# Two-layer transformer trunk with attention, gated mixing and routed experts

A Trainium2 kernel in Tile, and a series of changes to it. Each change is traced through the code, then its result is given.

The kernel runs 256 tokens of width 2048, as two tiles of 128, through an even layer (attention and pooling mixer, feed-forward) and an odd layer (spatial gating, top-2 routing over eight experts). Most weights arrive by DMA from the sync queue into `raw` tiles, and `split` turns each into a rounded part `wh` on ScalarE and a remainder `wl` on VectorE; `mm3` then adds three products per chunk into an `acc` bank. Many activations live in `unit` tiles, one tag shared by the inputs, gains, mixer outputs, token copies and gathered expert inputs. The residual stays in `self.h`, and pools such as `sgu`, `ffn` and `moe` are opened on the right side of SBUF as their stage begins. Data dependencies and slot releases order the engines, and `after` adds a few scheduling edges.

## The inputs

The reference program's inputs, by name, type and shape:

~~~text
x: float32 [1, 256, 2048]
even_w_in: float32 [1, 2048, 4096]
even_pool_w: float32 [1, 4, 256, 256]
even_pool_scale: float32 [1, 1024]
even_w_out: float32 [1, 2048, 2048]
even_ln1_g: float32 [1, 2048]
even_ln1_b: float32 [1, 2048]
even_ffn_w_gu: float32 [1, 2048, 11264]
even_ffn_w_down: float32 [1, 5632, 2048]
even_ln2_g: float32 [1, 2048]
even_ln2_b: float32 [1, 2048]
odd_w_in: float32 [1, 2048, 4096]
odd_sgu_ln_g: float32 [1, 2048]
odd_sgu_ln_b: float32 [1, 2048]
odd_sgu_w: float32 [1, 8, 128, 128]
odd_sgu_b: float32 [1, 8, 128]
odd_w_out: float32 [1, 2048, 2048]
odd_ln1_g: float32 [1, 2048]
odd_ln1_b: float32 [1, 2048]
odd_router: float32 [1, 2048, 8]
odd_moe_w_gu: float32 [1, 8, 2048, 2816]
odd_moe_w_down: float32 [1, 8, 1408, 2048]
odd_ln2_g: float32 [1, 2048]
odd_ln2_b: float32 [1, 2048]
~~~

## The kernel

This version passes the check below.

~~~python
import math
from contextlib import ExitStack
import numpy as np
import concourse.bass as bass
import concourse.tile as tile
from concourse import mybir
F32 = mybir.dt.float32
F32R = mybir.dt.float32r
BF16 = mybir.dt.bfloat16
I32 = mybir.dt.int32
AF = mybir.ActivationFunctionType
ALU = mybir.AluOpType
AX = mybir.AxisListType
P = 128
D = 2048
KC = D // P
NT = 2
CB = 512
NCB = D // CB
WINDOWS = (2, 4, 8, 16)
NEXP = 8
FF_BLOCKS = 5632 // CB
EXP_W = (512, 512, 384)
EXP_KC = 1408 // P
ALPHA = 4.0 ** 0.25
EPS = 1e-5
RSQRT_MAGIC = float(0x5F3759DF)
C_IDENT = 0
C_LT = 128
C_ONE = 256
C_IOTA1 = 384
C_IOTA8 = 512
C_MAIN = 520
C_NSUF = C_MAIN
C_NONE = C_NSUF + 128
C_NEG = C_NONE + 128
C_BAND = C_NEG + 128
C_ALL = C_BAND + 4 * 384
def make_consts():
    c = np.zeros((P, C_ALL), np.float32)
    i = np.arange(P)
    c[:, C_IDENT:C_IDENT + P] = np.eye(P)
    c[:, C_NSUF:C_NSUF + P] = np.where(i[:, None] >= i[None, :], -1.0, 0.0)
    c[:, C_NONE:C_NONE + P] = -1.0
    c[:, C_NEG:C_NEG + P] = np.where(i[:, None] >= i[None, :], -1e30, 0.0)
    c[:, C_LT:C_LT + P] = i[:, None] < i[None, :]
    c[:, C_ONE:C_ONE + P] = 1.0
    c[:, C_IOTA1:C_IOTA1 + P] = i[None, :] + 1
    c[:, C_IOTA8:C_IOTA8 + NEXP] = np.arange(NEXP)[None, :] - NEXP
    pos = np.arange(2 * P)
    for g, w in enumerate(WINDOWS):
        cnt = np.minimum(pos + 1, w).astype(np.float32)
        s, t = pos[:, None], pos[None, :]
        m = np.where((s <= t) & (s > t - w), np.float32(1.0) / cnt[None, :], np.float32(0.0))
        m = (m - np.eye(2 * P, dtype=np.float32)).astype(np.float32)
        o = C_BAND + g * 384
        c[:, o:o + 256] = m[:P]
        c[:, o + 256:o + 384] = m[P:, P:]
    return c
class Trunk:
    def __init__(self, ctx, tc, i, out):
        self.ctx, self.tc, self.nc, self.i, self.out = ctx, tc, tc.nc, i, out
    def pool(self, name, bufs=1, side=None, space=None):
        kw = {} if space is None else {"space": space}
        return self.tc.tile_pool(name=name, bufs=bufs, side=side, **kw)
    def acc(self):
        return self.pacc.tile([P, CB], F32, tag="acc", name="acc")
    def ps(self):
        return self.pps.tile([P, CB], F32, tag="ps", name="ps")
    def unit(self, name, dt=F32R, shape=None):
        return self.punit.tile(shape or [P, 8, P], dt, tag="unit", name=name)
    def after(self, ins, fence):
        if fence is not None:
            self.tc.add_manual_dep(ins.ins, fence.ins.name, mybir.DependencyInfo(
                mybir.DependencyClass.NoSync, mybir.DependencyReason.DATA), reason="order")
    def load_raw(self, src, kc, w, parts=1, tiles=None):
        src = src.rearrange("p (k n) -> p k n", k=kc)
        if tiles is None:
            raw = self.praw.tile([P, kc, w], F32, tag="raw", name="raw")
            tiles = [raw[:, q:q + kc // parts, :] for q in range(0, kc, kc // parts)]
        step = kc // len(tiles)
        for q, r in enumerate(tiles):
            self.nc.sync.dma_start(r, src[:, q * step:(q + 1) * step, :])
        return tiles
    def split(self, tiles, kc, w):
        nc = self.nc
        fence = self.fences.pop(0) if self.fences else None
        wh = self.pw.tile([P, kc, w], F32R, tag="wh", name="wh")
        wl = self.pw.tile([P, kc, w], F32R, tag="wl", name="wl")
        step = kc // len(tiles)
        for q, raw in enumerate(tiles):
            qs = slice(q * step, (q + 1) * step)
            self.after(nc.scalar.copy(wh[:, qs, :], raw), fence)
            self.after(nc.vector.tensor_tensor(wl[:, qs, :], raw, wh[:, qs, :].bitcast(F32), ALU.subtract), fence)
        return wh, wl
    def load_split(self, src, kc, w, parts=1):
        return self.split(self.load_raw(src, kc, w, parts), kc, w)
    def mm3(self, acc, xh, xl, wh, wl, first, last):
        mm = self.nc.tensor.matmul
        mm(acc, xh, wh, start=first, stop=False)
        mm(acc, xh, wl, start=False, stop=False)
        mm(acc, xl, wh, start=False, stop=last)
    def blocks(self, groups, lhs, tiles, w=CB):
        accs = {t: self.acc() for t in tiles}
        n = sum(g[2] for g in groups)
        k0 = 0
        for wh, wl, kc in groups:
            for t in tiles:
                for j in range(kc):
                    k = k0 + j
                    xh, xl = lhs(k, t)
                    self.mm3(accs[t][:, :w], xh, xl, wh[:, j, :], wl[:, j, :], k == 0, k == n - 1)
            k0 += kc
        return accs
    def block(self, groups, lhs, t, w=CB):
        return self.blocks(groups, lhs, [t], w)[t]
    def split_evac(self, src, hi, lo):
        self.nc.scalar.copy(hi, src)
        return self.nc.vector.tensor_tensor(lo, src, hi.bitcast(F32), ALU.subtract)
    def transpose4(self, src, n=4):
        ps = self.ps()
        for j in range(n):
            self.nc.tensor.transpose(ps[:, j * P:(j + 1) * P], src[:, j * P:(j + 1) * P], self.ident)
        return ps
    def load_gb(self, g, b):
        res = []
        for v in (g, b):
            cols = []
            for half in range(2):
                r = self.unit("gb", F32, [P, 1024])
                self.nc.sync.dma_start(r, v[half * 1024:(half + 1) * 1024].partition_broadcast(P))
                cols += [r[:, :CB], r[:, CB:]]
            res.append(cols)
        return res
    def stats_tile(self):
        return self.psm.tile([P, NCB, 6], F32, tag="stats", name="stats", bufs=4)
    def rstd(self, stats):
        nc, s = self.nc, self.psm
        mv = s.tile([P, 2], F32, tag="mv", name="mv", bufs=4)
        nc.vector.bn_aggr(mv, stats)
        v = s.tile([P, 1], F32, tag="lnv", name="lnv", bufs=4)
        y = s.tile([P, 1], F32, tag="lny", name="lny", bufs=4)
        q = s.tile([P, 1], F32, tag="lnq", name="lnq", bufs=4)
        nc.vector.tensor_scalar(v, mv[:, 1:2], EPS, None, ALU.add)
        nc.vector.tensor_scalar(y.bitcast(I32), v.bitcast(I32), -0.5, RSQRT_MAGIC, ALU.mult, ALU.add)
        for _ in range(3):
            nc.vector.scalar_tensor_tensor(q, y, v, y, ALU.mult, ALU.mult)
            nc.vector.tensor_scalar(q, q, -0.5, 1.5, ALU.mult, ALU.add)
            self.last = nc.vector.tensor_tensor(y, y, q, ALU.mult)
        return mv[:, 0:1], y
    def nmr(self, mean, rstd):
        r = self.psm.tile([P, 1], F32, tag="nmr", name="nmr", bufs=4)
        self.nc.vector.scalar_tensor_tensor(r, mean, -1.0, rstd, ALU.mult, ALU.mult)
        return r
    def ln_apply(self, x, mean, rstd, G, B, out=None):
        v = self.nc.vector
        v.scalar_tensor_tensor(x, x, mean, G, ALU.subtract, ALU.mult)
        v.scalar_tensor_tensor(x if out is None else out, x, rstd, B, ALU.mult, ALU.add)
    def add_stats(self, t, n, acc, stats, first):
        nc = self.nc
        hs = self.h[t][:, n * CB:(n + 1) * CB]
        if first:
            nc.vector.scalar_tensor_tensor(hs, hs, ALPHA, acc, ALU.mult, ALU.add)
        else:
            nc.vector.tensor_tensor(hs, hs, acc, ALU.add)
        if stats is not None:
            nc.vector.bn_stats(stats[:, n, :], hs)
    def ln_to_lhs(self, t, stats, which, xT):
        nc = self.nc
        mean, rstd = self.rstd(stats)
        self.fences += [self.last] * (1 if t == 0 else 7)
        gc, bc = self.lncols[:, 2 * which, :], self.lncols[:, 2 * which + 1, :]
        for half in range(2):
            xh = self.unit("xh")
            xl = self.unit("xl")
            for q in range(2):
                n = half * 2 + q
                hs = self.h[t][:, n * CB:(n + 1) * CB]
                nc.vector.tensor_scalar(hs, hs, mean, rstd, ALU.subtract, ALU.mult)
                ps = self.transpose4(hs).rearrange("p (c t) -> p c t", c=4)
                f = self.pln.tile([P, 4, P], F32, tag="lnT", name="lnT")
                for j in range(4):
                    c = n * 4 + j
                    nc.scalar.activation(f[:, j, :], ps[:, j, :], AF.Identity, bias=bc[:, c:c + 1],
                                         scale=gc[:, c:c + 1])
                self.split_evac(f, xh[:, q * 4:q * 4 + 4, :], xl[:, q * 4:q * 4 + 4, :])
            xT[t, half] = (xh, xl)
    def finish_h(self, G, B):
        v = self.nc.vector
        def piece(t, n, fence):
            hs = self.h[t][:, n * CB:(n + 1) * CB]
            self.after(v.tensor_tensor(hs, hs, G[n], ALU.mult), fence)
            v.tensor_tensor(hs, hs, B[n], ALU.add)
        self.todo = [(t, n, piece) for n in range(NCB) for t in range(NT)]
    def flush(self, fence, k=2):
        for _ in range(min(k, len(self.todo))):
            t, n, piece = self.todo.pop(0)
            piece(t, n, fence)
    @staticmethod
    def lhs_of(xT):
        def lhs(k, t):
            xh, xl = xT[t, k // 8]
            return xh[:, k % 8, :], xl[:, k % 8, :]
        return lhs
    def even_mixer(self):
        nc, i = self.nc, self.i
        xT = {}
        first = []
        def load_x(t, half):
            xh, xl = self.unit("x0h"), self.unit("x0l")
            raw = self.praw.tile([P, 8, P], F32, tag="raw", name="xraw")
            nc.sync.dma_start(raw, i["xT"][t, half].rearrange("p (k n) -> p k n", k=8))
            for q in range(2):
                qs = slice(q * 4, q * 4 + 4)
                self.split_evac(raw[:, qs, :], xh[:, qs, :], xl[:, qs, :])
            xT[t, half] = (xh, xl)
        for kg in range(4):
            if kg % 2 == 0:
                load_x(0, kg // 2)
            first.append((*self.load_split(i["even_w_in"][0, kg], 4, CB, parts=2 if kg == 0 else 1), 4))
            if kg % 2 == 0:
                load_x(1, kg // 2)
        self.load_consts()
        lhs = self.lhs_of(xT)
        with self.pool("att", side="right") as pa:
            self.pa = pa
            self.ca = pa.tile([P, C_ALL - C_MAIN], F32, tag="ca", name="ca", bufs=1)
            self.band = self.ca[:, C_BAND - C_MAIN:]
            self.nsuf = self.ca[:, 0:P]
            self.none = self.ca[:, P:2 * P]
            self.poolw = pa.tile([P, 4, 2, 256], F32, tag="poolw", name="poolw", bufs=1)
            self.pscale = pa.tile([P, 8], F32, tag="pscale", name="pscale", bufs=1)
            self.negm = pa.tile([P, P], BF16, tag="negm", name="negm", bufs=1)
            self.identb = pa.tile([P, P], BF16, tag="identb", name="identb", bufs=1)
            self.mixA = None
            self.mixP = None
            v = {}
            qk = {}
            for n in range(8):
                groups = first if n == 0 else [
                    (*self.load_split(i["even_w_in"][n, kg], 4, CB), 4) for kg in range(4)]
                if n == 2:
                    nc.sync.dma_start(self.ca, i["consts"][:, C_MAIN:C_ALL])
                    nc.vector.tensor_copy(self.negm, self.ca[:, 2 * P:3 * P])
                    nc.vector.tensor_copy(self.identb, self.ident)
                    nc.sync.dma_start(self.poolw, i["even_pool_w"].rearrange("p (g c d) -> p g c d", g=4, c=2))
                    nc.sync.dma_start(self.pscale, i["even_pool_scale"])
                if n == 0:
                    for t in range(NT):
                        v[t] = self.unit("v", F32, [P, 1024])
                if 2 <= n < 6:
                    qk[n] = self.unit("qkT", F32, [P, 4, 2 * P])
                if n == 6:
                    self.p = {}
                both = self.blocks(groups, lhs, range(NT)) if n == 0 else None
                for t in range(NT):
                    acc = both[t] if n == 0 else self.block(groups, lhs, t)
                    if n < 2:
                        nc.scalar.copy(v[t][:, n * CB:(n + 1) * CB], acc)
                    elif n < 6:
                        tok = pa.tile([P, CB], F32, tag="tok", name="tok", bufs=2)
                        nc.scalar.mul(tok, acc, 1.0 / math.sqrt(P) if n % 2 == 0 else 1.0)
                        ps = self.transpose4(tok).rearrange("p (c t) -> p c t", c=4)
                        nc.vector.tensor_copy(qk[n][:, :, t * P:(t + 1) * P], ps)
                    else:
                        p = pa.tile([P, CB], F32, tag="p", name="p", bufs=3)
                        nc.scalar.copy(p, acc)
                        self.p[t] = p
                        self.pool_mixer(n - 6, t)
                if n in (3, 5):
                    self.attention((n - 3) // 2, qk[n - 1], qk[n], v)
        mixA, mixP = self.mixA, self.mixP
        def mlhs(k, t):
            m = mixA if k < 8 else mixP
            return m[t][0][:, k % 8, :], m[t][1][:, k % 8, :]
        return mlhs
    def attention(self, half, qT, kT, v):
        nc, pa = self.nc, self.pa
        if self.mixA is None:
            self.mixA = {t: (self.unit("mAh"), self.unit("mAl")) for t in range(NT)}
        W = 3 * P
        for hl in range(4):
            head = half * 4 + hl
            Z = self.ps()
            mm = nc.tensor.matmul
            mm(Z[:, 0:256], kT[:, hl, 0:P], qT[:, hl, :], start=True, stop=False, skip_group_check=True)
            mm(Z[:, 256:W], kT[:, hl, P:], qT[:, hl, P:], start=False, stop=False, skip_group_check=True)
            mm(Z[:, 0:P], self.identb, self.negm, start=False, stop=False, skip_group_check=True)
            mm(Z[:, 256:W], self.identb, self.negm, start=False, stop=False, skip_group_check=True)
            L = pa.tile([P, W], F32, tag="attL", name="attL", bufs=2)
            nc.scalar.activation(L, Z[:, :W], AF.Abs)
            nc.scalar.activation(L, L, AF.Exp, scale=-1.0)
            nc.scalar.activation(L, L, AF.Ln, bias=1.0)
            nc.vector.scalar_tensor_tensor(L, Z[:, :W], 0.0, L, ALU.max, ALU.add)
            mm(Z[:, :W], self.nsuf, L, start=False, stop=False, skip_group_check=True)
            mm(Z[:, P:256], self.none, L[:, 256:W], start=False, stop=True, skip_group_check=True)
            a = pa.tile([P, W], F32, tag="atta", name="atta", bufs=2)
            nc.scalar.activation(a, Z[:, :W], AF.Exp)
            O = self.ps()
            hs = slice(head * P, (head + 1) * P)
            mm(O[:, 0:256], v[0][:, hs], a[:, 0:256], start=True, stop=False, skip_group_check=True)
            mm(O[:, P:256], v[1][:, hs], a[:, 256:W], start=False, stop=True, skip_group_check=True)
            for t in range(NT):
                hi, lo = self.mixA[t]
                self.split_evac(O[:, t * P:(t + 1) * P], hi[:, head, :], lo[:, head, :])
    def pool_mixer(self, n, t):
        nc, pa = self.nc, self.pa
        mm = nc.tensor.matmul
        if self.mixP is None:
            self.mixP = {}
        if t not in self.mixP:
            self.mixP[t] = (self.unit("mPh"), self.unit("mPl"))
        hi, lo = self.mixP[t]
        for gl in range(2):
            g = n * 2 + gl
            bo = g * 384
            ps = self.ps()
            for c in range(2):
                cs = slice(gl * 256 + c * P, gl * 256 + (c + 1) * P)
                o = ps[:, c * P:(c + 1) * P]
                if t == 0:
                    mm(o, self.p[0][:, cs], self.band[:, bo:bo + P], start=c == 0, stop=True, skip_group_check=True)
                else:
                    mm(o, self.p[0][:, cs], self.band[:, bo + P:bo + 256], start=c == 0, stop=False,
                       skip_group_check=True)
                    mm(o, self.p[1][:, cs], self.band[:, bo + 256:bo + 384], start=False, stop=True,
                       skip_group_check=True)
            dT = pa.tile([P, 2, P], F32, tag="dT", name="dT", bufs=2)
            nc.scalar.copy(dT, ps[:, 0:256].rearrange("p (c t) -> p c t", c=2))
            y = self.ps()
            for d in range(2):
                for c in range(2):
                    mm(y[:, d * P:(d + 1) * P], self.poolw[:, g, c, d * P:(d + 1) * P], dT[:, c, :],
                       start=d == 0 and c == 0, stop=c == 1, skip_group_check=True)
            for d in range(2):
                ch = g * 2 + d
                sc = self.pscale[:, ch:ch + 1]
                ys = y[:, d * P:(d + 1) * P]
                nc.scalar.mul(hi[:, ch, :], ys, sc)
                nc.vector.scalar_tensor_tensor(lo[:, ch, :], ys, sc, hi[:, ch, :].bitcast(F32),
                                               ALU.mult, ALU.subtract)
    def out_proj(self, w, lhs, g, b, router=None):
        stats = [self.stats_tile() for _ in range(NT)]
        for n in range(NCB):
            groups = [(*self.load_split(w[n, kg], 4, CB), 4) for kg in range(4)]
            if n == NCB - 1:
                G, B = self.load_gb(g, b)
                if router is not None:
                    self.load_ahead()
            for t in range(NT):
                acc = self.block(groups, lhs, t)
                self.add_stats(t, n, acc, stats[t], True)
                if router is not None:
                    if n > 0:
                        router(t, n - 1)
                    if n == NCB - 1:
                        router(t, n)
        return stats, G, B
    def ffn(self, xT, G, B):
        nc, i = self.nc, self.i
        lhs = self.lhs_of(xT)
        stats = [self.stats_tile() for _ in range(NT)]
        with self.pool("ffn", side="right") as pf:
            def gate_up(j):
                accs = {}
                hT = {}
                for u in range(2):
                    groups = [(*self.load_split(i["even_ffn_gu"][j, u, kg], 4, CB), 4) for kg in range(4)]
                    for t in range(NT):
                        accs[u, t] = self.block(groups, lhs, t)
                        if j == 1 or (j == 0 and u == 1):
                            self.flush(self.lo_ins)
                        if u == 1:
                            hT[t] = self.swiglu(pf, accs[0, t], accs[1, t], CB, 4, "f")
                return hT
            def down(j, hT, last):
                groups = [(*self.load_split(i["even_ffn_down"][j, n], 4, CB), 4) for n in range(NCB)]
                order = [(t, n) for t in range(NT) for n in range(NCB)] if last else \
                        [(t, n) for n in range(NCB) for t in range(NT)]
                G = B = None
                if last:
                    G, B = self.load_gb(i["even_ln2_g"], i["even_ln2_b"])
                for t, n in order:
                    acc = self.block([groups[n]], lambda k, t: (hT[t][0][:, k, :], hT[t][1][:, k, :]), t)
                    self.add_stats(t, n, acc, stats[t] if last else None, j == 0)
                return G, B
            prev = None
            self.finish_h(G, B)
            self.lo_ins = None
            for j in range(FF_BLOCKS):
                hT = gate_up(j)
                if prev is not None:
                    down(j - 1, prev, False)
                prev = hT
            G, B = down(FF_BLOCKS - 1, prev, True)
        return stats, G, B
    def swiglu(self, pf, gate, up, w, nch, tag):
        nc = self.nc
        s = self.pln.tile([P, CB], F32, tag="lnT", name="silu")
        nc.scalar.activation(s[:, :w], gate[:, :w], AF.Silu)
        nc.vector.tensor_tensor(s[:, :w], s[:, :w], up[:, :w], ALU.mult)
        ps = self.transpose4(s, nch)
        hi = pf.tile([P, 4, P], F32R, tag="hTh", name="hTh", bufs=4)
        lo = pf.tile([P, 4, P], F32R, tag="hTl", name="hTl", bufs=4)
        pv = ps[:, :w].rearrange("p (c t) -> p c t", c=nch)
        self.lo_ins = self.split_evac(pv, hi[:, :nch, :], lo[:, :nch, :])
        return hi, lo
    def sgu(self, xT, G0, B0):
        nc, i = self.nc, self.i
        lhs = self.lhs_of(xT)
        mix = {}
        with self.pool("sgu", side="right") as pg:
            wT = pg.tile([P, 8, P], F32, tag="sguw", name="sguw", bufs=1)
            bB = pg.tile([P, 8, P], F32, tag="sgub", name="sgub", bufs=1)
            v = {(t, hf): pg.tile([P, 1024], F32, tag="sguv", name="sguv", bufs=4)
                 for t in range(NT) for hf in range(2)}
            mT = {}
            self.finish_h(G0, B0)
            stats = [self.stats_tile() for _ in range(NT)]
            G = B = None
            for n in range(8):
                groups = [(*self.load_split(i["odd_w_in"][n, kg], 4, CB), 4) for kg in range(4)]
                if n == 1:
                    nc.sync.dma_start(wT, i["odd_sgu_w"].rearrange("p (g t) -> p g t", g=8))
                    nc.sync.dma_start(bB.rearrange("p g t -> p (g t)"), i["odd_sgu_b"].partition_broadcast(P))
                    nc.gpsimd.affine_select(wT, wT, pattern=[[0, 8], [1, P]], compare_op=ALU.is_ge, fill=0.0,
                                            base=0, channel_multiplier=-1)
                if n == 3:
                    G, B = self.load_gb(i["odd_sgu_ln_g"], i["odd_sgu_ln_b"])
                for t in range(NT):
                    acc = self.block(groups, lhs, t)
                    if n < 4:
                        vs = v[t, n // 2][:, (n % 2) * CB:(n % 2 + 1) * CB]
                        nc.scalar.activation(vs, acc, AF.Gelu_apprx_tanh)
                        bs = nc.vector.bn_stats(stats[t][:, n, :], vs)
                        if n in (1, 2):
                            self.flush(bs)
                        if n == 3:
                            mean, rstd = self.rstd(stats[t])
                            for q in range(4):
                                vs = v[t, q // 2][:, (q % 2) * CB:(q % 2 + 1) * CB]
                                self.ln_apply(vs, mean, rstd, G[q], B[q])
                                ps = self.ps()
                                for j in range(4):
                                    c = q * 4 + j
                                    nc.tensor.matmul(ps[:, j * P:(j + 1) * P],
                                                     v[t, q // 2][:, (c % 8) * P:(c % 8 + 1) * P],
                                                     wT[:, c // 2, :], start=True, stop=True)
                                if q % 2 == 0:
                                    mT[t, q // 2] = self.unit("mT", F32)
                                nc.vector.tensor_tensor(
                                    mT[t, q // 2][:, (q % 2) * 4:(q % 2) * 4 + 4, :].rearrange(
                                        "p (g c) t -> p g c t", c=2),
                                    ps.rearrange("p (g c t) -> p g c t", g=2, c=2),
                                    bB[:, q * 2:q * 2 + 2, :].unsqueeze(2).to_broadcast([P, 2, 2, P]),
                                    ALU.add)
                    else:
                        q = n - 4
                        u = pg.tile([P, CB], F32, tag="sguu", name="sguu", bufs=2)
                        nc.scalar.activation(u, acc, AF.Gelu_apprx_tanh)
                        ps = self.transpose4(u).rearrange("p (c t) -> p c t", c=4)
                        m = self.pln.tile([P, 4, P], F32, tag="lnT", name="sgum")
                        cs = slice((q % 2) * 4, (q % 2) * 4 + 4)
                        nc.vector.tensor_tensor(m, ps, mT[t, q // 2][:, cs, :], ALU.mult)
                        if q % 2 == 0:
                            mix[t, q // 2] = (self.unit("mxh"), self.unit("mxl"))
                        hi, lo = mix[t, q // 2]
                        self.split_evac(m, hi[:, cs, :], lo[:, cs, :])
        return self.lhs_of(mix)
    def router_prep(self, pm):
        nc, i = self.nc, self.i
        self.gR = pm.tile([P, KC, NEXP], F32, tag="gR", name="gR", bufs=1)
        bR = pm.tile([P, KC, NEXP], F32, tag="bR", name="bR", bufs=1)
        cols = pm.tile([P, 2, KC], F32, tag="rcols", name="rcols", bufs=1)
        red = pm.tile([P, 2 * NEXP], F32, tag="rred", name="rred", bufs=1)
        self.rows = pm.tile([P, 2 * NEXP], F32, tag="rrows", name="rrows", bufs=1)
        nc.sync.dma_start(bR, i["odd_router"].rearrange("p (k e) -> p k e", k=KC))
        nc.sync.dma_start(cols, i["ln_cols"][:, 4 * KC:].rearrange("p (a c) -> p a c", a=2))
        for a, dst in ((0, self.gR), (1, bR)):
            nc.vector.tensor_tensor(dst, bR, cols[:, a, :].unsqueeze(2).to_broadcast([P, KC, NEXP]), ALU.mult)
            nc.vector.tensor_reduce(red[:, a * NEXP:(a + 1) * NEXP], dst.rearrange("p k e -> p e k"), AX.X, ALU.add)
        ps = self.ps()
        nc.tensor.matmul(ps[:, :2 * NEXP], self.c[:, C_ONE:C_ONE + P], red, start=True, stop=True)
        nc.vector.tensor_copy(self.rows, ps[:, :2 * NEXP])
        self.lg = self.acc()
    def router_step(self, t, n):
        nc = self.nc
        ps = self.transpose4(self.h[t][:, n * CB:(n + 1) * CB])
        rT = self.pln.tile([P, CB], F32, tag="lnT", name="rT")
        nc.scalar.copy(rT, ps)
        for j in range(4):
            k = n * 4 + j
            nc.tensor.matmul(self.lg[:, t * NEXP:(t + 1) * NEXP], rT[:, j * P:(j + 1) * P], self.gR[:, k, :],
                             start=k == 0 and t == 0, stop=k == KC - 1, skip_group_check=True)
    def load_ahead(self):
        self.ahead = []
        for u in range(2):
            for kg in range(4):
                n = u * 4 + kg
                tiles = None
                if 4 <= n < 7:
                    tiles = [self.unit("ahead", F32, [P, 2, CB]) for _ in range(2)]
                elif n == 7:
                    tiles = [self.pm.tile([P, 4, P], F32, tag="hTh", name="ahead", bufs=4).rearrange(
                        "p a b -> p (a b)").unsqueeze(1) for _ in range(4)]
                self.ahead.append(self.load_raw(self.i["odd_moe_gu"][0, u, kg], 4, CB, tiles=tiles))
        tiles = [self.pm.tile([P, 4, P], F32, tag="hTl", name="ahead", bufs=4).rearrange(
            "p a b -> p (a b)").unsqueeze(1) for _ in range(4)]
        self.ahead.append(self.load_raw(self.i["odd_moe_gu"][0, 2, 0], 4, CB, tiles=tiles))
    def moe(self, pm, stats, G, B):
        nc, tc, i = self.nc, self.tc, self.i
        xtok = {}
        sel, pos1, gg = {}, {}, {}
        mm = nc.tensor.matmul
        for t in range(NT):
            gg[t] = pm.tile([P, 2 * P], F32R, tag="gg", name="gg", bufs=2)
            nc.vector.tensor_copy(gg[t][:, :P], self.ident)
            nc.gpsimd.memset(gg[t][:, P:].bitcast(F32), 0.0)
        for t in range(NT):
            mean, rstd = self.rstd(stats[t])
            if t == 0:
                self.fences += [self.last]
            nmr = self.nmr(mean, rstd)
            lrow = pm.tile([P, NEXP], F32, tag="lrow", name="lrow", bufs=2)
            logits = pm.tile([P, NEXP], F32, tag="logits", name="logits", bufs=2)
            nc.vector.scalar_tensor_tensor(lrow, self.rows[:, :NEXP], nmr, self.rows[:, NEXP:],
                                           ALU.mult, ALU.add)
            nc.vector.scalar_tensor_tensor(logits, self.lg[:, t * NEXP:(t + 1) * NEXP], rstd, lrow,
                                           ALU.mult, ALU.add)
            sel[t], gates = self.top2(logits)
            if t == 1:
                self.fences += [self.last] * 3
            gv = gg[t][:, P:P + 2 * NEXP].rearrange("p (e s) -> p e s", s=2)
            nc.scalar.copy(gv[:, :, 0], gates)
            nc.vector.tensor_tensor(gv[:, :, 1], gates, gv[:, :, 0].bitcast(F32), ALU.subtract)
            pp = self.ps()
            mm(pp[:, :NEXP], self.c[:, C_LT:C_LT + P], sel[t], start=True, stop=t == 0)
            if t == 1:
                mm(pp[:, :NEXP], self.c[:, C_ONE:C_ONE + P], sel[0], start=False, stop=True)
            pos1[t] = pm.tile([P, NEXP], F32, tag="pos1", name="pos1", bufs=2)
            nc.vector.scalar_tensor_tensor(pos1[t], pp[:, :NEXP], 1.0, sel[t], ALU.add, ALU.mult)
            for half in range(2):
                xtok[t, half] = (self.unit("xth", shape=[P, 1024]), self.unit("xtl", shape=[P, 1024]))
            for n in range(NCB):
                hs = self.h[t][:, n * CB:(n + 1) * CB]
                if t:
                    nc.scalar.activation(hs, hs, AF.Identity, bias=nmr, scale=rstd)
                    nc.vector.tensor_tensor(hs, hs, G[n], ALU.mult)
                    nc.vector.tensor_tensor(hs, hs, B[n], ALU.add)
                else:
                    self.ln_apply(hs, mean, rstd, G[n], B[n])
                xh, xl = xtok[t, n // 2]
                cs = slice((n % 2) * CB, (n % 2 + 1) * CB)
                nc.scalar.copy(xh[:, cs], hs)
                nc.gpsimd.tensor_tensor(xl[:, cs], hs, xh[:, cs].bitcast(F32), ALU.subtract)
        cnt = self.ps()
        mm(cnt[:, :NEXP], self.c[:, C_ONE:C_ONE + P], sel[0], start=True, stop=False)
        mm(cnt[:, :NEXP], self.c[:, C_ONE:C_ONE + P], sel[1], start=False, stop=True)
        most = pm.tile([P, 1], I32, tag="most", name="most", bufs=1)
        nc.vector.tensor_reduce(most, cnt[:, :NEXP], AX.X, ALU.max)
        fstats = [self.stats_tile() for _ in range(NT)]
        gat = self.gather(xtok, [pos1[t][:, 0:2] for t in range(NT)], gg, 0, 0)
        for q in range(4):
            gat[3](q)
        for e in range(NEXP):
            cur = gat
            hT = self.expert_up(e, cur, e % 2)
            step = None
            if e % 2 and e + 1 < NEXP:
                gat = self.gather(xtok, [pos1[t][:, e + 1:e + 3] for t in range(NT)], gg, e + 1, 0)
                step = gat[3]
            self.expert_down(e, cur, e % 2, hT, e == 0, fstats if e == NEXP - 1 else None, step)
        G, B = self.load_gb(i["odd_ln2_g"], i["odd_ln2_b"])
        most_v = nc.values_load(most[0:1, 0:1], min_val=0, max_val=2 * P)
        with tc.If(most_v > P):
            pr = pm.tile([P, NT, NEXP], F32, tag="pr", name="pr", bufs=1)
            for t in range(NT):
                nc.vector.tensor_copy(pr[:, t, :], pos1[t])
            with tc.For_i(0, NEXP) as e:
                gat = self.gather(xtok, [pr[:, t, 0:1] for t in range(NT)], gg, 0, P, num=1)
                for q in range(4):
                    gat[3](q)
                hT = self.expert_up(e, gat, 0)
                self.expert_down(e, gat, 0, hT, False, None)
                sh = pm.tile([P, NT, 3 * NEXP], F32, tag="sh", name="sh", bufs=1)
                for t in range(NT):
                    gv = gg[t][:, P:P + 2 * NEXP]
                    nc.vector.tensor_copy(sh[:, t, :NEXP], pr[:, t, :])
                    nc.vector.tensor_copy(sh[:, t, NEXP:], gv.bitcast(F32))
                    nc.vector.tensor_copy(pr[:, t, 0:NEXP - 1], sh[:, t, 1:NEXP])
                    nc.vector.tensor_copy(gv[:, 0:2 * NEXP - 2], sh[:, t, NEXP + 2:3 * NEXP])
            for t in range(NT):
                for n in range(NCB):
                    nc.vector.bn_stats(fstats[t][:, n, :], self.h[t][:, n * CB:(n + 1) * CB])
        k = 0
        for t in range(NT):
            mean, rstd = self.rstd(fstats[t])
            nmr = self.nmr(mean, rstd)
            for n in range(NCB):
                hs = self.h[t][:, n * CB:(n + 1) * CB]
                if k % 3 == 2:
                    self.ln_apply(hs, mean, rstd, G[n], B[n])
                else:
                    nc.scalar.activation(hs, hs, AF.Identity, bias=nmr, scale=rstd)
                    nc.vector.tensor_tensor(hs, hs, G[n], ALU.mult)
                    nc.gpsimd.tensor_tensor(hs, hs, B[n], ALU.add)
                nc.sync.dma_start(self.out[t * P:(t + 1) * P, n * CB:(n + 1) * CB], hs)
                k += 1
    def top2(self, logits):
        nc, s = self.nc, self.pm
        vec = nc.vector
        def small(tag, w=NEXP):
            return s.tile([P, w], F32, tag=tag, name=tag, bufs=2)
        m8 = small("m8")
        vec.max(m8, logits)
        eq = small("eq")
        i8 = self.c[:, C_IOTA8:C_IOTA8 + NEXP]
        idx = small("idx", 1)
        ohs = []
        for r in range(2):
            if r == 0:
                vec.tensor_scalar(eq, logits, m8[:, 0:1], None, ALU.is_equal)
            else:
                vec.scalar_tensor_tensor(eq, logits, m8[:, 1:2], ohs[0], ALU.is_equal, ALU.is_gt)
            vec.tensor_tensor(eq, eq, i8, ALU.mult)
            vec.tensor_reduce(idx, eq, AX.X, ALU.min)
            oh = small(f"oh{r}")
            vec.tensor_scalar(oh, i8, idx, None, ALU.is_equal)
            ohs.append(oh)
        ex = small("ex", 1)
        w1 = small("w1", 1)
        w2 = small("w2", 1)
        vec.tensor_tensor(ex, m8[:, 1:2], m8[:, 0:1], ALU.subtract)
        nc.scalar.activation(ex, ex, AF.Exp)
        vec.tensor_scalar(w1, ex, 1.0, None, ALU.add)
        vec.reciprocal(w1, w1)
        vec.tensor_tensor(w2, ex, w1, ALU.mult)
        sel = small("sel")
        gates = small("gates")
        self.last = vec.tensor_tensor(sel, ohs[0], ohs[1], ALU.add)
        vec.tensor_scalar(gates, ohs[0], w1, None, ALU.mult)
        vec.scalar_tensor_tensor(gates, ohs[1], w2, gates, ALU.mult, ALU.add)
        return sel, gates
    def gather(self, xtok, pos, gg, e, offset, num=2):
        nc, pm = self.nc, self.pm
        mm = nc.tensor.matmul
        Dt = []
        for t in range(NT):
            d = pm.tile([P, 2, P], F32R, tag="Dt", name="Dt", bufs=2)[:, :num, :]
            for p in range(num):
                if offset:
                    nc.vector.tensor_scalar(d[:, p, :], self.iota1, float(offset), pos[t][:, p:p + 1],
                                            ALU.add, ALU.is_equal)
                else:
                    nc.vector.tensor_scalar(d[:, p, :], self.iota1, pos[t][:, p:p + 1], None, ALU.is_equal)
            Dt.append(d)
        xe = {}
        us = {}
        def quarter(q):
            for part in range(2):
                if q % (3 - num) == 0:
                    us[part] = self.unit("xe", shape=[P, (3 - num) * 4, num * P])
                u = us[part][:, q % (3 - num) * 4:q % (3 - num) * 4 + 4, :]
                for r in range(2):
                    ps = self.ps()
                    for j in range(2):
                        o = ps[:, j * num * P:(j + 1) * num * P]
                        c = q * 4 + r * 2 + j
                        cs = slice((c % 8) * P, (c % 8 + 1) * P)
                        for t in range(NT):
                            mm(o, xtok[t, c // 8][part][:, cs], Dt[t].rearrange("p a b -> p (a b)"),
                               start=j == 0 and t == 0, stop=t == 1, skip_group_check=True)
                    nc.scalar.copy(u[:, r * 2:r * 2 + 2, :],
                                   ps[:, :2 * num * P].rearrange("p (c t) -> p c t", c=2))
                xe[q, part] = u
        DTs, gss = [], []
        for p in range(num):
            ps = self.ps()
            for t in range(NT):
                mm(ps[:, t * 256:(t + 1) * 256], Dt[t][:, p, :], gg[t], start=t == 0, stop=True,
                   skip_group_check=True)
            DT = pm.tile([P, NT, P], F32R, tag="DT", name="DT", bufs=3)
            pv = ps.rearrange("p (a b) -> p a b", a=2)
            nc.scalar.copy(DT, pv[:, :, 0:P])
            gs = pm.tile([P, 1], F32, tag="gs", name="gs", bufs=4)
            nc.vector.tensor_reduce(gs, pv[:, :, P + 2 * (e + p):P + 2 * (e + p) + 2], AX.XY, ALU.add)
            DTs.append(DT)
            gss.append(gs)
        return xe, DTs, gss, quarter
    def expert_up(self, e, gat, p):
        i, pm = self.i, self.pm
        xe = gat[0]
        def lhs(k, t):
            ts = slice(p * P, (p + 1) * P)
            return xe[k // 4, 0][:, k % 4, ts], xe[k // 4, 1][:, k % 4, ts]
        hT = []
        for b, w in enumerate(EXP_W):
            accs = []
            for u in range(2):
                groups = []
                for kg in range(4):
                    if b < 2:
                        src = i["odd_moe_gu"][e, b * 2 + u, kg]
                    else:
                        src = i["odd_moe_gu2"][e, u, kg]
                    raw = self.ahead.pop(0) if self.ahead else self.load_raw(src, 4, w)
                    groups.append((*self.split(raw, 4, w), 4))
                accs.append(self.block(groups, lhs, 0, w))
            hT.append(self.swiglu(pm, accs[0], accs[1], w, w // P, "m"))
        return hT
    def expert_down(self, e, gat, p, hT, first, stats, step=None):
        nc, i, pm = self.nc, self.i, self.pm
        DT, gs = gat[1][p], gat[2][p]
        def lhs(k, t):
            return hT[k // 4][0][:, k % 4, :], hT[k // 4][1][:, k % 4, :]
        for n in range(NCB):
            if step is not None:
                step(n)
            groups = []
            for kg, kc in enumerate((4, 4, 3)):
                o = kg * 4 * CB * P
                src = i["odd_moe_down"][e, n][o:o + kc * CB * P].rearrange("(p m) -> p m", p=P)
                groups.append((*self.load_split(src, kc, CB), kc))
            acc = self.block(groups, lhs, 0)
            yh = pm.tile([P, CB], F32R, tag="yh", name="yh", bufs=2)
            yl = pm.tile([P, CB], F32R, tag="yl", name="yl", bufs=1)
            nc.scalar.mul(yh, acc, gs)
            nc.vector.scalar_tensor_tensor(yl, acc, gs, yh.bitcast(F32), ALU.mult, ALU.subtract)
            for t in range(NT):
                ps = self.ps()
                nc.tensor.matmul(ps, DT[:, t, :], yh, start=True, stop=False)
                nc.tensor.matmul(ps, DT[:, t, :], yl, start=False, stop=True)
                self.add_stats(t, n, ps, None if stats is None else stats[t], first)
    def load_consts(self):
        nc, i = self.nc, self.i
        nc.sync.dma_start(self.c, i["consts"][:, 0:C_MAIN])
        nc.sync.dma_start(self.lncols, i["ln_cols"][:, :4 * KC].rearrange("p (a c) -> p a c", a=4))
    def build(self):
        nc, ctx, i = self.nc, self.ctx, self.i
        e = ctx.enter_context
        pc = e(self.pool("const"))
        self.psm = e(self.pool("small"))
        self.pln = e(self.pool("ln", 2))
        self.praw = e(self.pool("raw", 4))
        self.pw = e(self.pool("w", 4))
        self.punit = e(self.pool("units", 18))
        self.pacc = e(self.pool("acc", 4, space=bass.MemoryType.PSUM))
        self.pps = e(self.pool("ps", 4, space=bass.MemoryType.PSUM))
        self.c = pc.tile([P, C_MAIN], F32, tag="c", name="c")
        self.fences = []
        self.lncols = pc.tile([P, 4, KC], F32, tag="lncols", name="lncols")
        self.ident = self.c[:, C_IDENT:C_IDENT + P]
        self.iota1 = self.c[:, C_IOTA1:C_IOTA1 + P]
        nc.scalar.preload_act_table_set("natural_log_exp_and_others")
        mlhs = self.even_mixer()
        ph = e(self.pool("h", side="right"))
        self.h = [ph.tile([P, D], F32, tag=f"h{t}", name=f"h{t}") for t in range(NT)]
        for t in range(NT):
            nc.sync.dma_start(self.h[t], i["x"][t * P:(t + 1) * P, :])
        stats, G, B = self.out_proj(i["even_w_out"], mlhs, i["even_ln1_g"], i["even_ln1_b"])
        xT = {}
        for t in range(NT):
            self.ln_to_lhs(t, stats[t], 0, xT)
        stats, G, B = self.ffn(xT, G, B)
        xT = {}
        for t in range(NT):
            self.ln_to_lhs(t, stats[t], 1, xT)
        mlhs = self.sgu(xT, G, B)
        pm = e(self.pool("moe", side="right"))
        self.pm = pm
        self.router_prep(pm)
        stats, G, B = self.out_proj(i["odd_w_out"], mlhs, i["odd_ln1_g"], i["odd_ln1_b"], self.router_step)
        self.moe(pm, stats, G, B)
def trunk_kernel(tc, i, out):
    with ExitStack() as ctx:
        Trunk(ctx, tc, i, out).build()
def pack_cols(w, cols, kgroups, width):
    kc = w.shape[0] // (P * kgroups)
    v = np.stack([w[:, c:c + width] for c in cols])
    v = v.reshape(len(cols), kgroups, kc, P, width)
    return np.ascontiguousarray(v.transpose(0, 1, 3, 2, 4)).reshape(len(cols), kgroups, P, kc * width)
def layouts(x, even_w_in, even_pool_w, even_pool_scale, even_w_out, even_ln1_g, even_ln1_b,
            even_ffn_w_gu, even_ffn_w_down, even_ln2_g, even_ln2_b,
            odd_w_in, odd_sgu_ln_g, odd_sgu_ln_b, odd_sgu_w, odd_sgu_b, odd_w_out,
            odd_ln1_g, odd_ln1_b, odd_router, odd_moe_w_gu, odd_moe_w_down,
            odd_ln2_g, odd_ln2_b):
    a = {}
    x2 = np.ascontiguousarray(x[0])
    a["x"] = x2
    a["xT"] = np.ascontiguousarray(
        x2.reshape(NT, P, 2, 8, P).transpose(0, 2, 4, 3, 1)).reshape(NT, 2, P, 8 * P)
    a["consts"] = make_consts()
    cols = [3072, 3584, 1024, 2048, 1536, 2560, 0, 512]
    a["even_w_in"] = pack_cols(even_w_in[0], cols, 4, CB)
    a["even_pool_w"] = np.ascontiguousarray(
        even_pool_w[0].reshape(4, 2, P, 256).transpose(2, 0, 1, 3)).reshape(P, 4 * 2 * 256)
    a["even_pool_scale"] = np.ascontiguousarray(even_pool_scale[0].reshape(8, P).T)
    wo = pack_cols(even_w_out[0], range(0, D, CB), 4, CB)
    a["even_w_out"] = np.ascontiguousarray(wo[:, [2, 3, 0, 1]])
    for n, v in (("even_ln1_g", even_ln1_g), ("even_ln1_b", even_ln1_b), ("even_ln2_g", even_ln2_g),
                 ("even_ln2_b", even_ln2_b), ("odd_ln1_g", odd_ln1_g), ("odd_ln1_b", odd_ln1_b),
                 ("odd_ln2_g", odd_ln2_g), ("odd_ln2_b", odd_ln2_b),
                 ("odd_sgu_ln_g", odd_sgu_ln_g), ("odd_sgu_ln_b", odd_sgu_ln_b)):
        a[n] = np.ascontiguousarray(v[0])
    ff = FF_BLOCKS * CB
    cols = [c for j in range(FF_BLOCKS) for c in (j * CB, ff + j * CB)]
    a["even_ffn_gu"] = pack_cols(even_ffn_w_gu[0], cols, 4, CB).reshape(FF_BLOCKS, 2, 4, P, 4 * CB)
    wd = even_ffn_w_down[0].reshape(FF_BLOCKS, 4, P, NCB, CB)
    a["even_ffn_down"] = np.ascontiguousarray(wd.transpose(0, 3, 2, 1, 4)).reshape(FF_BLOCKS, NCB, P, 4 * CB)
    a["odd_w_in"] = pack_cols(odd_w_in[0], [2048, 2560, 3072, 3584, 0, 512, 1024, 1536], 4, CB)
    a["ln_cols"] = np.ascontiguousarray(np.stack(
        [v[0].reshape(KC, P).T for v in (even_ln1_g, even_ln1_b, even_ln2_g, even_ln2_b, odd_ln1_g, odd_ln1_b)],
        axis=1)).reshape(P, 6 * KC)
    a["odd_sgu_w"] = np.ascontiguousarray(odd_sgu_w[0].transpose(2, 0, 1)).reshape(P, 8 * P)
    a["odd_sgu_b"] = np.ascontiguousarray(odd_sgu_b[0].reshape(8 * P))
    a["odd_w_out"] = pack_cols(odd_w_out[0], range(0, D, CB), 4, CB)
    a["odd_router"] = np.ascontiguousarray(
        odd_router[0].reshape(KC, P, NEXP).transpose(1, 0, 2)).reshape(P, KC * NEXP)
    ed = EXP_KC * P
    gu = odd_moe_w_gu[0]
    a["odd_moe_gu"] = np.stack([pack_cols(gu[x], [0, ed, CB, ed + CB], 4, CB) for x in range(NEXP)])
    a["odd_moe_gu2"] = np.stack([pack_cols(gu[x], [2 * CB, ed + 2 * CB], 4, EXP_W[2]) for x in range(NEXP)])
    wd = odd_moe_w_down[0].reshape(NEXP, EXP_KC, P, NCB, CB)
    a["odd_moe_down"] = np.concatenate(
        [np.ascontiguousarray(wd[:, k:k + kc].transpose(0, 3, 2, 1, 4)).reshape(NEXP, NCB, P * kc * CB)
         for k, kc in ((0, 4), (4, 4), (8, 3))], axis=2)
    return a
def build_nc(shapes):
    import concourse.bacc as bacc
    nc = bacc.Bacc("TRN2", target_bir_lowering=False, num_devices=1, dynamic_dma_scratch_size=1024)
    i = {n: nc.dram_tensor(f"in_{n}_dram", s, F32, kind="ExternalInput").ap() for n, s in shapes.items()}
    out = nc.dram_tensor("out_0_dram", (NT * P, D), F32, kind="ExternalOutput").ap()
    with tile.TileContext(nc) as tc:
        trunk_kernel(tc, i, out)
    return nc
def kernel(**inputs):
    from concourse.bass_utils import run_bass_kernel_spmd as run
    a = layouts(**{n: np.asarray(v) for n, v in inputs.items()})
    nc = build_nc({n: v.shape for n, v in a.items()})
    r = run(nc, [{f"in_{n}_dram": v for n, v in a.items()}], core_ids=[0])
    return r.results[0]["out_0_dram"].reshape(1, NT * P, D)
~~~

## The check

Each version is built for the chip and then run in the instruction-level simulator with its race detector on. The run must end, and the outputs must be finite and agree with the reference within bounds. A version can fail by a data race (a PSUM bank conflict among them), a semaphore race, a deadlock, NaN or inf, wrong values, a read of memory that it has not written, or a refusal by the build. The simulator fills memory that was never written with NaN and refuses most reads of bytes that still belong to an earlier tile. Tile gives a tile its slot at its first write; tiles of one tag take their slots in the order in which the code first writes them, while other ready work may be reordered; a deadlock over slots is found when the kernel is built.

## Change 1, to the kernel above

~~~diff
--- before.py
+++ after.py
@@ -346,7 +346,7 @@
             if n == NCB - 1:
                 G, B = self.load_gb(g, b)
                 if router is not None:
-                    self.load_ahead()
+                    self.ahead = []
             for t in range(NT):
                 acc = self.block(groups, lhs, t)
                 self.add_stats(t, n, acc, stats[t], True)
@@ -400,8 +400,8 @@
         nc.scalar.activation(s[:, :w], gate[:, :w], AF.Silu)
         nc.vector.tensor_tensor(s[:, :w], s[:, :w], up[:, :w], ALU.mult)
         ps = self.transpose4(s, nch)
-        hi = pf.tile([P, 4, P], F32R, tag="hTh", name="hTh", bufs=4)
-        lo = pf.tile([P, 4, P], F32R, tag="hTl", name="hTl", bufs=4)
+        hi = pf.tile([P, 4, P], F32R, tag="hTh", name="hTh", bufs=4 if tag == "f" else 3)
+        lo = pf.tile([P, 4, P], F32R, tag="hTl", name="hTl", bufs=4 if tag == "f" else 3)
         pv = ps[:, :w].rearrange("p (c t) -> p c t", c=nch)
         self.lo_ins = self.split_evac(pv, hi[:, :nch, :], lo[:, :nch, :])
         return hi, lo
@@ -456,7 +456,7 @@
                                     ALU.add)
                     else:
                         q = n - 4
-                        u = pg.tile([P, CB], F32, tag="sguu", name="sguu", bufs=2)
+                        u = pg.tile([P, CB], F32, tag="sguu", name="sguu", bufs=1)
                         nc.scalar.activation(u, acc, AF.Gelu_apprx_tanh)
                         ps = self.transpose4(u).rearrange("p (c t) -> p c t", c=4)
                         m = self.pln.tile([P, 4, P], F32, tag="lnT", name="sgum")
@@ -741,9 +741,9 @@
         pc = e(self.pool("const"))
         self.psm = e(self.pool("small"))
         self.pln = e(self.pool("ln", 2))
-        self.praw = e(self.pool("raw", 4))
+        self.praw = e(self.pool("raw", 5))
         self.pw = e(self.pool("w", 4))
-        self.punit = e(self.pool("units", 18))
+        self.punit = e(self.pool("units", 17))
         self.pacc = e(self.pool("acc", 4, space=bass.MemoryType.PSUM))
         self.pps = e(self.pool("ps", 4, space=bass.MemoryType.PSUM))
         self.c = pc.tile([P, C_MAIN], F32, tag="c", name="c")
~~~

The change empties `ahead` instead of calling `load_ahead`, gives the mixture's `hTh` and `hTl` three slots, `sguu` one, `raw` five and `units` seventeen. Two things are to be checked: whether `sgu` can obtain every `unit` slot for `mix` while `xT` and `mT` tiles are still live, and whether the pools open during `moe` fit together in a partition of SBUF.

At `n == 6` of `sgu` the live `unit` tiles are eight of `xT`, read by blocks through `n == 7`, two `mT[t, 1]`, four `mix[t, 0]` and four `mix[t, 1]`: 18 against 17. Only `mxl` of `t == 1` has to wait for a later block. The `t == 0` block of `n == 7` is the last reader of `xT[0, 0]` and `xT[0, 1]`; it needs `wh` and `wl` slots that `n == 6` has given up and an `acc` bank, but no new `unit`. It runs, four units come free, and `mxl` proceeds. The single `sguu` slot is freed by the four transposes of each `u`.

Open during `moe` are const 2.28125 KiB, small 1, ln 4, `raw` 40, `w` 64, `units` 68 and `h` 16: 195.28125. With `load_ahead` uncalled, only `swiglu` requests `hTh` and `hTl` there, with 3 slots for the three blocks of `EXP_W`, so the pool is 27.46875 KiB. `expert_down` reads all three and comes before the next expert's `swiglu`, so the slots come back. The sum, 222.75 KiB, equals that of the kernel above, below the 224 of the Trainium skill's "SBUF — State Buffer". `sgu`, at 26 KiB, needs less.

Verdict: it passes the check.

Result: the version passed the check.

## Change 2, on top of change 1

~~~diff
--- before.py
+++ after.py
@@ -346,7 +346,7 @@
             if n == NCB - 1:
                 G, B = self.load_gb(g, b)
                 if router is not None:
-                    self.ahead = []
+                    self.load_ahead()
             for t in range(NT):
                 acc = self.block(groups, lhs, t)
                 self.add_stats(t, n, acc, stats[t], True)
~~~

The change calls `load_ahead` again in `out_proj`, in the version with seventeen `units`, five `raw` slots and three-slot `hTh` and `hTl` tiles in the mixture. Two things are to be checked: whether the `bufs=4` requests for `hTh` and `hTl` in `load_ahead` agree with `swiglu` and fit in SBUF, and whether the `ahead`, `gb`, `xtok` and `xe` tiles can all obtain `unit` slots.

`load_ahead` asks `self.pm` for tags `hTh` and `hTl` with `bufs=4` during the odd `out_proj`. Afterwards `moe` calls `expert_up(e, cur, e % 2)`, which calls `swiglu(pm, accs[0], accs[1], w, w // P, "m")` on the same pool. There `bufs=4 if tag == "f" else 3` gives 3. One tag of one pool has one slot count, and `hTh` is now declared with 4 and then 3. The contradiction is met at the `hi` line for block 0 of expert 0, before the `lo` line repeats it for `hTl`.

Four slots would not fit either: the pools beside `moe` take 195.28125 KiB and `moe` would take 31.46875, together 226.75 of 224. That is met second, since the pool's size needs every tag, and `yh`, `yl`, `pr` and `sh` are requested after this call.

In `out_proj` the `unit` tiles form no circle: eight `mix`, four `gb` and six `ahead` make 18 of 17, and the last `ahead` gets a slot when the `t == 0` block of `n == 3` finishes with `mix`. The build stops at the `hTh` request, before slots for `xtok` and `xe` are given out.

Verdict: the build refuses it.

Result: the version was refused by the build.

~~~text
AssertionError: In a pool, same tags must have the same bufs, align_bytes and offset, but bufs 3 != 4 or align_bytes 32 != 32 or offset None != None for hTh
  line 773, in build: self.moe(pm, stats, G, B)
  line 567, in moe: hT = self.expert_up(e, cur, e % 2)
  line 709, in expert_up: hT.append(self.swiglu(pm, accs[0], accs[1], w, w // P, "m"))
  line 403, in swiglu: hi = pf.tile([P, 4, P], F32R, tag="hTh", name="hTh", bufs=4 if tag == "f" else 3)
~~~

## Change 3, to the kernel above

~~~diff
--- before.py
+++ after.py
@@ -741,9 +741,9 @@
         pc = e(self.pool("const"))
         self.psm = e(self.pool("small"))
         self.pln = e(self.pool("ln", 2))
-        self.praw = e(self.pool("raw", 4))
+        self.praw = e(self.pool("raw", 5))
         self.pw = e(self.pool("w", 4))
-        self.punit = e(self.pool("units", 18))
+        self.punit = e(self.pool("units", 17))
         self.pacc = e(self.pool("acc", 4, space=bass.MemoryType.PSUM))
         self.pps = e(self.pool("ps", 4, space=bass.MemoryType.PSUM))
         self.c = pc.tile([P, C_MAIN], F32, tag="c", name="c")
~~~

The change raises the `raw` pool from four slots to five and lowers the `units` pool from eighteen to seventeen. Two things are to be checked: whether seventeen `unit` slots let `sgu` and the `load_ahead` stage proceed without a circular wait, and whether the resized pools, together with the `sgu` and later the `moe` pool, fit in a partition of SBUF.

At `n == 6` of `sgu`, eight `xT`, two `mT` and eight `mix` tiles want 18 `unit` slots of 17. The last `mxl` waits for the `t == 0` block of `n == 7`, the last reader of four `xT` tiles, which asks for no unit. At `load_ahead`, eight `mix`, four `gb` and six `ahead` tiles also make 18; the last waits for the `t == 0` block of `n == 3`, whose weights were loaded earlier. Neither wait closes a circle.

Per partition, const takes 2.28125 KiB, small 1, ln 4, `raw` 5 × 8 = 40, `w` 64, `units` 17 × 4 = 68 and `h` 16: 195.28125. The Trainium skill's "SBUF — State Buffer" gives 224 KiB less the descriptor scratch, here `dynamic_dma_scratch_size=1024`, so 223. That leaves at most 27.71875 KiB.

The `sgu` pool holds `sguw` 4, `sgub` 4, `sguv` 4 × 4 and `sguu` 2 × 2: 28 KiB. It does not fit. The `moe` pool, 31.46875 KiB, would not fit beside 195.28125 either, but `sgu` is opened first.

Verdict: the build refuses it.

Result: the version was refused by the build.

~~~text
ValueError: Not enough space for pool "sgu" with 28 kb per partition, max_allocated=0 in MemoryType.SB. There was 27.5625 kb per partition left
  Pool allocated at kernel.py:412
  line 839, in kernel: nc = build_nc({n: v.shape for n, v in a.items()})
  line 834, in build_nc: trunk_kernel(tc, i, out)
  line 775, in trunk_kernel: with ExitStack() as ctx:
~~~

## Change 4, to the kernel above

~~~diff
--- before.py
+++ after.py
@@ -346,7 +346,7 @@
             if n == NCB - 1:
                 G, B = self.load_gb(g, b)
                 if router is not None:
-                    self.load_ahead()
+                    self.ahead = []
             for t in range(NT):
                 acc = self.block(groups, lhs, t)
                 self.add_stats(t, n, acc, stats[t], True)
@@ -456,7 +456,7 @@
                                     ALU.add)
                     else:
                         q = n - 4
-                        u = pg.tile([P, CB], F32, tag="sguu", name="sguu", bufs=2)
+                        u = pg.tile([P, CB], F32, tag="sguu", name="sguu", bufs=1)
                         nc.scalar.activation(u, acc, AF.Gelu_apprx_tanh)
                         ps = self.transpose4(u).rearrange("p (c t) -> p c t", c=4)
                         m = self.pln.tile([P, 4, P], F32, tag="lnT", name="sgum")
~~~

The change sets `ahead` to an empty list in place of the `load_ahead` call and gives `sguu` one slot instead of two. Two things are to be checked: whether `expert_up` loads the right weights for every group of the first expert through `load_raw` and `split`, and whether each `u` in `sgu` is fully read by `transpose4` before the next one takes the slot.

`expert_up` evaluates `self.ahead.pop(0) if self.ahead else self.load_raw(src, 4, w)`. The list exists, set in the odd `out_proj`, and is empty, so every group is loaded from its own `src`. For expert 0 these are `odd_moe_gu[0, b * 2 + u, kg]` for the first two blocks and `odd_moe_gu2[0, u, kg]` for the third. `layouts` packs columns `[0, ed, CB, ed + CB]` in that order, so `u == 0` is the gate and `u == 1` the up half. `load_raw` returns one `[P, 4, w]` tile, and `split` with `step` 4 covers all four chunks.

Each `u` is written by one activation and read only by the four transposes of `transpose4`. The next `u` takes the slot after they release it. Their `ps` bank is released by the multiply into `m`, and `m` by `split_evac`. The `mix` tiles it writes bring `unit` to 8 `xT`, 2 `mT` and 8 `mix` at `n == 6`, exactly 18 of 18. Nothing in that chain needs a later `u`, so the slot always comes back.

Verdict: it passes the check.

Result: the version passed the check.

## Change 5, on top of change 4

~~~diff
--- before.py
+++ after.py
@@ -741,9 +741,9 @@
         pc = e(self.pool("const"))
         self.psm = e(self.pool("small"))
         self.pln = e(self.pool("ln", 2))
-        self.praw = e(self.pool("raw", 4))
+        self.praw = e(self.pool("raw", 5))
         self.pw = e(self.pool("w", 4))
-        self.punit = e(self.pool("units", 18))
+        self.punit = e(self.pool("units", 17))
         self.pacc = e(self.pool("acc", 4, space=bass.MemoryType.PSUM))
         self.pps = e(self.pool("ps", 4, space=bass.MemoryType.PSUM))
         self.c = pc.tile([P, C_MAIN], F32, tag="c", name="c")
~~~

The change raises the `raw` pool from four slots to five and lowers `units` from eighteen to seventeen, in the version with an empty `ahead` and one `sguu` slot. Two things are to be checked: whether the pools open during `moe`, with four-slot `hTh` and `hTl`, fit in a partition of SBUF, and whether `sgu` can obtain every `unit` slot for `mix` while `xT` and `mT` are live.

`swiglu` requests `hTh` and `hTl` with `bufs=4` in `pm`, so these two tags take 16 KiB per partition whether or not `ahead` is filled. `yh` takes 4, `yl` 2, `DT` 3, `Dt` 2, `gg` 2, `gR` and `bR` 1, and the small tags, padded to 32 bytes, 1.46875: the `moe` pool is 31.46875 KiB. Beside it stand const 2.28125, small 1, ln 4, `raw` 5 × 8 = 40, `w` 64, `units` 17 × 4 = 68 and `h` 16, together 195.28125. The sum is 226.75 KiB, while the Trainium skill's "SBUF — State Buffer" gives 224 before any scratch. The `moe` pool has no room.

The `sgu` pool, opened earlier, holds 4 + 4 + 16 + 2 = 26 KiB and makes 221.28125, which fits. Its `unit` demand peaks at 18 during `n == 6`: eight `xT`, two `mT`, eight `mix`. The one waiting `mxl` gets its slot when the `t == 0` block of `n == 7` finishes with four `xT` tiles, and that block requests no unit. The refusal therefore falls on `moe`.

Verdict: the build refuses it.

Result: the version was refused by the build.

~~~text
ValueError: Not enough space for pool "moe" with 31.46875 kb per partition, max_allocated=0 in MemoryType.SB. There was 27.5625 kb per partition left
  Pool allocated at kernel.py:769
  line 839, in kernel: nc = build_nc({n: v.shape for n, v in a.items()})
  line 834, in build_nc: trunk_kernel(tc, i, out)
  line 775, in trunk_kernel: with ExitStack() as ctx:
~~~

## Change 6, on top of change 4

~~~diff
--- before.py
+++ after.py
@@ -456,7 +456,7 @@
                                     ALU.add)
                     else:
                         q = n - 4
-                        u = pg.tile([P, CB], F32, tag="sguu", name="sguu", bufs=1)
+                        u = pg.tile([P, CB], F32, tag="sguu", name="sguu", bufs=2)
                         nc.scalar.activation(u, acc, AF.Gelu_apprx_tanh)
                         ps = self.transpose4(u).rearrange("p (c t) -> p c t", c=4)
                         m = self.pln.tile([P, 4, P], F32, tag="lnT", name="sgum")
@@ -741,8 +741,8 @@
         pc = e(self.pool("const"))
         self.psm = e(self.pool("small"))
         self.pln = e(self.pool("ln", 2))
-        self.praw = e(self.pool("raw", 4))
-        self.pw = e(self.pool("w", 4))
+        self.praw = e(self.pool("raw", 6))
+        self.pw = e(self.pool("w", 3))
         self.punit = e(self.pool("units", 18))
         self.pacc = e(self.pool("acc", 4, space=bass.MemoryType.PSUM))
         self.pps = e(self.pool("ps", 4, space=bass.MemoryType.PSUM))
~~~

The change restores two `sguu` slots, raises the `raw` pool from four slots to six and lowers the `w` pool from four to three. Two things are to be checked: whether `block`, called for both values of `t` over four groups, can release a `wh` and `wl` slot for the fourth, and whether the last `down` can obtain `groups[3]` given its order of `acc` tiles.

`block` for `t == 0` first writes its `acc` with group 0, and `block` for `t == 1` first writes the next `acc` also with group 0. With groups 0 to 2 in the three `wh` and `wl` slots, the group 0 matmuls of both `t` are ready, whatever group 3 does. They release group 0, and group 3 is split into its slots.

The last `down` uses `order` with `t` outside and `n` inside, and each `groups[n]` serves one column block. `groups[0]` is read at (0, 0) and again at (1, 0), so three groups hold all three slots until the second pass. `acc` tiles are first written in code order: (0, 0), (0, 1), (0, 2), (0, 3), (1, 0). The `acc` of (1, 0) must follow that of (0, 3), whose first matmul needs `groups[3]`. `groups[3]` needs a `wh` slot, which `groups[0]` gives up only after (1, 0). The circle is closed.

The `raw` tile of `groups[3]` stays held, and five `odd_w_in` loads, whose `wh` come later, fill the other `raw` slots.

Verdict: it deadlocks.

Result: the version deadlocked.

~~~text
DeadlockException: Deadlock detected!
Tile wh_6501 (needed by I-6503, InstTensorCopy from kernel.py::93) is waiting for a slot of tag 'wh' (without tag= or offset=, a tile's tag is its name) of pool 'w' (bufs=3); all of that tag's slots are held by wh_6483, wh_6489, wh_6495.
Tile raw_6921 (needed by I-6922, InstDMACopy from kernel.py::83) is waiting for a slot of tag 'raw' (without tag= or offset=, a tile's tag is its name) of pool 'raw' (bufs=6); all of that tag's slots are held by raw_6499, raw_6789, raw_6795, raw_6801, raw_6807, raw_6915.
If the tiles on a line above must be live at the same time, raise bufs= for their tag or give some of them another tag.
  line 839, in kernel: nc = build_nc({n: v.shape for n, v in a.items()})
  line 833, in build_nc: with tile.TileContext(nc) as tc:
~~~
